# A change to a kernel

A Trainium2 kernel in Tile for eight cores. Each change is traced through the code before it is run; then its result is given, and at the end why.

## The inputs

From the reference program:

~~~python
D_MODEL = 1024
BATCH = 1
SEQ = 1024
DEPTH = 2
CTX_LEN = 256
GRID_W = 64
ROPE_BASE = 10000.0
Q_BLOCK = 128
RMS_EPS = 1e-6
LN_EPS = 1e-5
A_WIDTH = 512
A_KERNEL = 31
B_HEADS = 4
B_HEAD_DIM = 64
B_V_DIM = 2 * B_HEAD_DIM
B_QK_COLS = B_HEADS * 2 * B_HEAD_DIM
B_WIDTH = B_HEADS * B_V_DIM
AB_IN = 2 * A_WIDTH + 2 * B_QK_COLS + B_WIDTH
AB_OUT = A_WIDTH + B_WIDTH
C_HEADS = 16
C_NOPE = 64
C_ROPE = 32
C_V = 64
C_Q_RANK = 768
C_KV_RANK = 256
C_IN = C_Q_RANK + C_KV_RANK + C_ROPE
FFN_HIDDEN = 2816
FFN_KERNEL = 3
N_EVEN = (DEPTH + 1) // 2
N_ODD = DEPTH // 2
kernel_name = 'hybrid_conv_diffattn_mla_dit_trunk'
_drawn_inputs = setup_float32
def setup_float32(seed: int = 0) -> dict:
    key = jax.random.key(0)
    ks = iter(jax.random.split(key, 40))
    def nrm(shape, scale):
        return jax.random.normal(next(ks), shape, jnp.float32) * scale
    def gain(shape):
        return 1.0 + nrm(shape, 0.05)
    D = D_MODEL
    F = FFN_HIDDEN
    return {
        'x': nrm((BATCH, SEQ, D), 1.0),
        'c': nrm((BATCH, D), 1.0),
        'ctx': nrm((BATCH, CTX_LEN, D), 1.0),
        'c_ctx': nrm((D,), 1.0),
        'ada_w': nrm((DEPTH, D, 6 * D), 0.5 * D ** -0.5),
        'ada_b': nrm((DEPTH, 6 * D), 0.02),
        'norm_mix_pre': gain((DEPTH, D)),
        'norm_mix_post': gain((DEPTH, D)),
        'norm_ffn_pre': gain((DEPTH, D)),
        'norm_ffn_post': gain((DEPTH, D)),
        'ffn_w_up': nrm((DEPTH, D, 2 * F), D ** -0.5),
        'ffn_conv_w': nrm((DEPTH, FFN_KERNEL, F), FFN_KERNEL ** -0.5),
        'ffn_conv_b': nrm((DEPTH, F), 0.02),
        'ffn_w_down': nrm((DEPTH, F, D), F ** -0.5),
        'ab_w_in': nrm((N_EVEN, D, AB_IN), D ** -0.5),
        'a_conv_w': nrm((N_EVEN, A_KERNEL, A_WIDTH), A_KERNEL ** -0.5),
        'a_conv_b': nrm((N_EVEN, A_WIDTH), 0.02),
        'a_ln_g': gain((N_EVEN, A_WIDTH)),
        'a_ln_b': nrm((N_EVEN, A_WIDTH), 0.02),
        'b_lambda': nrm((N_EVEN, 4, B_HEAD_DIM), 0.1),
        'b_subln': gain((N_EVEN, B_V_DIM)),
        'ab_w_out': nrm((N_EVEN, AB_OUT, D), AB_OUT ** -0.5),
        'c_w_in': nrm((N_ODD, D, C_IN), D ** -0.5),
        'c_q_norm': gain((N_ODD, C_Q_RANK)),
        'c_kv_norm': gain((N_ODD, C_KV_RANK)),
        'c_w_uq': nrm((N_ODD, C_Q_RANK, C_HEADS * (C_NOPE + C_ROPE)), C_Q_RANK ** -0.5),
        'c_w_ukv': nrm((N_ODD, C_KV_RANK, C_HEADS * (C_NOPE + C_V)), C_KV_RANK ** -0.5),
        'c_w_out': nrm((N_ODD, C_HEADS * C_V, D), (C_HEADS * C_V) ** -0.5),
    }
def setup_float32(seed=0):
    import zlib
    import numpy as np
    out = dict(_drawn_inputs(seed))
    spreads = {}
    factors = {'norm_mix_pre': 3.671,
     'norm_ffn_post': 2.856,
     'ffn_conv_b': 7.992,
     'a_conv_b': 7.653,
     'a_ln_g': 5.226,
     'a_ln_b': 8.0,
     'b_lambda': 7.274,
     'b_subln': 3.791,
     'c_q_norm': 8.0,
     'c_kv_norm': 3.805}
    for name, (base, spread) in spreads.items():
        noise = np.random.default_rng([zlib.crc32(name.encode()), seed]).standard_normal(out[name].shape)
        drawn = base * np.exp(spread * noise) if base else spread * noise
        out[name] = jnp.asarray(drawn.astype(out[name].dtype))
    for name, factor in factors.items():
        out[name] = (out[name] * factor).astype(out[name].dtype)
    return out
def setup_inputs():
    return {k: jnp.asarray(v).astype(jnp.bfloat16) for k, v in setup_float32(0).items()}
~~~

## The kernel

This version passes the check below. Parts that the changes do not touch are left out, as marked.

~~~python
import numpy as np
import concourse.bass as bass
import concourse.tile as tile
from concourse import mybir
BF = mybir.dt.bfloat16
F32 = mybir.dt.float32
HF = mybir.dt.float16
ACTF = mybir.ActivationFunctionType
ALU = mybir.AluOpType
AX = mybir.AxisListType
P = 128
GROUPS = [list(range(8))]
RMS_EPS = 1e-6
LN_EPS = 1e-5
LAMBDA_INIT = 0.2
def input_shard_spec():
    return {}
def rope_tables(dim, pos_rows, pos_cols):
    half = dim // 4
    inv = 10000.0 ** (-np.arange(half, dtype=np.float64) / half)
    ar = inv[:, None] * pos_rows[None, :]
    ac = inv[:, None] * pos_cols[None, :]
    ang = np.concatenate([ar, ar, ac, ac], axis=0)
    return np.cos(ang).astype(np.float32), np.sin(ang).astype(np.float32)
def rot_matrix(dim):
    half = dim // 4
    m = np.zeros((dim, dim), np.float32)
    for base in (0, dim // 2):
        for i in range(half):
            m[base + half + i, base + i] = -1.0
            m[base + i, base + half + i] = 1.0
    return m
def kernel(tc, ins, outs):
    nc = tc.nc
    out = outs[0]
    pid = nc.partition_id()
    tok = np.arange(1024)
    cos0, sin0 = rope_tables(64, tok // 64, tok % 64)
    tab0 = nc.inline_tensor(np.stack([np.concatenate([cos0, cos0]), np.concatenate([sin0, sin0])], 1).astype(np.float16), name="rope0")
    cos1, sin1 = rope_tables(32, tok // 64, tok % 64)
    t1 = np.tile(np.stack([cos1, sin1], 1).reshape(32, 2, 8, 128).transpose(2, 0, 1, 3), (1, 4, 1, 1))
    tab1 = nc.inline_tensor(np.ascontiguousarray(t1), name="rope1")
    r0 = np.zeros((128, 128), np.float32)
    r0[:64, :64] = rot_matrix(64)
    r0[64:, 64:] = rot_matrix(64)
    r1 = np.kron(np.eye(4, dtype=np.float32), rot_matrix(32))
    cst = nc.inline_tensor(np.concatenate([np.eye(128, dtype=np.float32), r0, r1], 1), name="csts")
    em = np.ones((8, 2), np.float32)
    em[0, 0] = 0.0
    em[7, 1] = 0.0
    emt = nc.inline_tensor(em, name="edge_mask")
    from contextlib import ExitStack
    with ExitStack() as es:
        body(tc, nc, ins, out, pid, tab0, tab1, cst, emt, es)
def body(tc, nc, ins, out, pid, tab0, tab1, cst, emt, es):
    cp = es.enter_context(tc.sbuf_pool(name="cp", bufs=1))
    wp = es.enter_context(tc.sbuf_pool(name="wp", bufs=7))
    pp = es.enter_context(tc.psum_pool(name="pp", bufs=2))
    uid = [0]
    def nm(s):
        uid[0] += 1
        return f"{s}_{uid[0]}"
    def ps_mm():
        return pp.tile([P, 512], F32, tag="mm", bufs=3, name=nm("mm"))
    def ps_mx():
        return pp.tile([P, 512], F32, tag="mx", bufs=2, name=nm("mx"))
    def ps_o():
        return pp.tile([P, 512], F32, tag="o", bufs=2, name=nm("o"))
    def ps_t(dt=F32):
        return pp.tile([P, 512] if dt == F32 else [P, 1024], dt, tag="t", bufs=1, name=nm("t"))
    WS = 4224
    def wslot():
        return wp.tile([P, WS], BF, tag="w", name=nm("w"))
    def wslot2():
        return wqp.tile([P, WS], BF, tag="w2", bufs=3, name=nm("v"))
    def act(o, i, f, **k):
        nc.scalar.activation(o, i, f, **k)
    def tables(name):
        tc.keep_in_program_order(nc.scalar.preload_act_table_set(name))
    LNEXP, SILU = "natural_log_exp_and_others", "silu_and_others"
    tables(LNEXP)
    pin = tc.keep_in_program_order
    def coll(outt, send, pattern, key):
        with tc.collective(replica_groups=GROUPS, shared_outs=[outt], sems=1) as cc:
            (recv,) = cc.sems
            kw = {key: pattern}
            inc = cc.remote_dma_broadcast_einops(outt, send, remote_sem=recv, **kw)
            cc.wait_inc(recv, 16, acquire=[outt])
    cstf = cp.tile([P, 384], F32, name="cstf")
    nc.scalar.dma_start(out=cstf[:], in_=cst[:])
    cstb = cp.tile([P, 384], BF, name="cstb")
    nc.vector.tensor_copy(cstb[:], cstf[:])
    cst16 = cp.tile([P, 384], HF, name="cst16")
    nc.vector.tensor_copy(cst16[:], cstf[:])
    ident = cstb[:, 0:128]
    ident16 = cst16[:, 0:128]
    identf = cstf[:, 0:128]
    rot0 = cst16[:, 128:256]
    rot1 = cst16[:, 256:384]
    ones = cp.tile([P, 128], BF, name="ones")
    nc.vector.memset(ones[:], 1.0)
    eps_r = cp.tile([P, 1], F32, name="eps_r")
    nc.vector.memset(eps_r[:], RMS_EPS)
    onesf = cp.tile([P, 128], F32, name="onesf")
    nc.vector.memset(onesf[:], 1.0)
    crow = cp.tile([2, 128], BF, name="crow")
    nc.sync.dma_start(out=crow[0:1, :], in_=ins["c"][:, bass.ds(pid * 128, 128)])
    nc.sync.dma_start(out=crow[1:2, :], in_=ins["c_ctx"][bass.ds(pid * 128, 128)].unsqueeze(0))
    vrow = cp.tile([P, 5, 128], BF, name="vrow")
    nc.vector.memset(vrow[:], 0.0)
    lrow = cp.tile([16, 64], BF, name="lrow")
    VOFF = {}
    def vload(eng, key, t, r, src, n):
        eng.dma_start(out=vrow[r:r + n, t, :], in_=src)
        VOFF[key] = t * 128 + r
    vload(nc.scalar, "ada_b", 0, 0, ins["ada_b"][:, :].rearrange("l (a b) -> (l a) b", b=128), 96)
    vload(nc.scalar, "mix_pre", 0, 96, ins["norm_mix_pre"][:, :].rearrange("l (a b) -> (l a) b", b=128), 16)
    vload(nc.scalar, "mix_post", 0, 112, ins["norm_mix_post"][:, :].rearrange("l (a b) -> (l a) b", b=128), 16)
    def ada_src(l, c0, n):
        return ins["ada_w"][l, bass.ds(pid * 128, 128), c0:c0 + n]
    edge = cp.tile([P, 2], F32, name="edge")
    nc.gpsimd.dma_start(out=vrow[0:1, 4, 0:64], in_=ins["a_conv_b"][:, bass.ds(pid * 64, 64)])
    nc.gpsimd.dma_start(out=vrow[0:1, 4, 64:128], in_=ins["a_conv_b"][:, bass.ds(pid * 64, 64)])
    VOFF["acb"] = 512
    nc.gpsimd.dma_start(out=vrow[1:32, 4, 0:64], in_=ins["a_conv_w"][0, :, bass.ds(pid * 64, 64)])
    nc.gpsimd.dma_start(out=vrow[1:32, 4, 64:128], in_=ins["a_conv_w"][0, :, bass.ds(pid * 64, 64)])
    VOFF["acw"] = 513
    def more_vloads():
        g = nc.gpsimd
        g = nc.sync
        vload(g, "ffn_pre", 1, 0, ins["norm_ffn_pre"][:, :].rearrange("l (a b) -> (l a) b", b=128), 16)
        vload(g, "ffn_post", 1, 16, ins["norm_ffn_post"][:, :].rearrange("l (a b) -> (l a) b", b=128), 16)
        vload(g, "cb", 1, 32, ins["ffn_conv_b"][:, :].rearrange("l (a b) -> (l a) b", b=128), 44)
        vload(g, "subln", 1, 76, ins["b_subln"][:, :], 1)
        vload(g, "qn", 1, 77, ins["c_q_norm"][0].rearrange("(a b) -> a b", b=128), 6)
        vload(g, "kvn", 1, 83, ins["c_kv_norm"][0].rearrange("(a b) -> a b", b=128), 2)
        for l in range(2):
            vload(g, f"cw{l}", 2 + l, 0, ins["ffn_conv_w"][l].rearrange("k (a b) -> (k a) b", b=128), 66)
        g.dma_start(out=lrow[0:8, :], in_=ins["a_ln_g"][0].rearrange("(a b) -> a b", b=64))
        g.dma_start(out=lrow[8:16, :], in_=ins["a_ln_b"][0].rearrange("(a b) -> a b", b=64))
        g.dma_start(out=edge[:], in_=emt[bass.ds(pid, 1), :].to_broadcast([P, 2]))
    pb_cm = tc.sbuf_pool(name="pb", bufs=1)
    pb = pb_cm.__enter__()
    pa_cm = tc.sbuf_pool(name="pa", bufs=1)
    pa = pa_cm.__enter__()
    MS = {mybir.EngineType.Activation, mybir.EngineType.DVE, mybir.EngineType.SP, mybir.EngineType.Pool}
    ms_cm = tc.manual_schedule(engines=MS)
    ms_cm.__enter__()
    C0 = 166
    xres = cp.tile([P, 8, C0], F32, name="xres")
    xa = pa.tile([P, 1024], BF, name="xa")
    xb = pa.tile([38, 1024], BF, name="xb")
    nc.sync.dma_start(out=xa[:], in_=ins["x"][0, bass.ds(pid * 128, 128), :])
    nc.sync.dma_start(out=xb[0:32, :], in_=ins["ctx"][0, bass.ds(pid * 32, 32), :])
    adaA = wslot()[:, 0:2048]
    nc.sync.dma_start(out=adaA, in_=ada_src(0, 0, 2048))
    win = pa.tile([P, 8, 384], BF, name="win")
    wsrc = ins["ab_w_in"][0].rearrange("(k p) n -> p k n", p=128)
    adasA = cp.tile([P, 32], F32, name="adasA")
    for dst, off, n in ((0, 1024 + pid * 64, 64), (64, 1536 + pid * 64, 64), (256, pid * 64, 64), (320, 512 + pid * 64, 64)):
        nc.sync.dma_start(out=win[:, :, dst:dst + n], in_=wsrc[:, :, bass.ds(off, n)])
    nc.sync.dma_start(out=win[:, :, 128:256], in_=wsrc[:, :, bass.ds(2048 + (pid // 2) * 128, 128)])
    cT = cp.tile([P, 2], BF, name="cT")
    pt = ps_t(BF)
    nc.tensor.transpose(pt[:, 0:2], crow[:, :], ident[0:2, 0:2])
    csig = cp.tile([P, 2], F32, name="csig")
    nc.vector.tensor_scalar(csig[:], pt[:, 0:2], -1.0, 80.0, op0=ALU.mult, op1=ALU.min)
    act(csig[:], csig[:], ACTF.Exp)
    nc.vector.tensor_scalar(csig[:], csig[:], 1.0, None, op0=ALU.add)
    nc.vector.reciprocal(csig[:], csig[:])
    nc.vector.tensor_tensor(cT[:], pt[:, 0:2], csig[:], op=ALU.mult)
    mods = [{}, {}]
    M0, M1 = mods
    def ada_mm(ps, tiles):
        for j, w in enumerate(tiles):
            nc.tensor.matmul(ps[:, 2 * j:2 * j + 2], lhsT=w, rhs=cT[:], start=True, stop=True)
    def ada_post(raw, lms, key):
        n = 16 * len(lms)
        tot = cp.tile([P, n], F32, name=f"adat{key}")
        nc.vector.tensor_reduce(tot[:], raw[:].rearrange("p r f -> p f r"), axis=AX.X, op=ALU.add)
        for j, (l, m) in enumerate(lms):
            mod = cp.tile([P, 8, 2], F32, name=f"mod{l}{m}")
            nc.vector.tensor_tensor(mod[:], tot[:, 16 * j:16 * j + 16].rearrange("p (a v) -> p a v", v=2),
                                    vcol("ada_b", l * 48 + m * 8, 8).unsqueeze(2).to_broadcast([P, 8, 2]), op=ALU.add)
            if m in (0, 3):
                mods[l]["b1" if m == 0 else "b2"] = mod
            else:
                nme, g, plus = {1: ("s1", "mix_pre", 1.0), 2: ("g1", "mix_post", 0.0), 4: ("s2", "ffn_pre", 1.0), 5: ("g2", "ffn_post", 0.0)}[m]
                t = cp.tile([P, 8, 2], F32, name=f"{nme}_{l}")
                nc.vector.scalar_tensor_tensor(t[:], mod[:], plus, vcol(g, l * 8, 8).unsqueeze(2).to_broadcast([P, 8, 2]), op0=ALU.add, op1=ALU.mult)
                mods[l][nme] = t
    ps = ps_o()
    ada_mm(ps, [adaA[:, j * 128:(j + 1) * 128] for j in range(16)])
    rawA = cp.tile([P, 8, 32], F32, name="rawA")
    ssq = pa.tile([P, 2], F32, name="ssq")
    nc.vector.memset(ssq[:, 1:2], 1.0)
    rst = pa.tile([P, 2], F32, name="rst")
    xn = pa.tile([P, 1024], HF, name="xn")
    xnc = pa.tile([32, 1024], HF, name="xnc")
    hsend = pa.tile([P, 8, 160], HF, name="hsend")
    hx = [pa.tile([P, 8, 4, 160], HF, name=f"hx{i}") for i in range(2)]
    hc = pa.tile([P, 8, 256], HF, name="hc")
    act(xn[:], xa[:], ACTF.Square, accum_out=ssq[:, 0:1])
    nc.vector.scalar_tensor_tensor(xnc[:], xb[0:32], 1.0, xb[0:32], op0=ALU.mult, op1=ALU.mult, accum_out=ssq[0:32, 1:2])
    nc.vector.tensor_scalar(rst[:], ssq[:], 1.0 / 1024, RMS_EPS, op0=ALU.mult, op1=ALU.add)
# ... lines 206 to 210 left out
    ptx = pp.tile([P, 1024], HF, tag="mm", bufs=3, name="ptx")
    ptc = pp.tile([P, 1024], HF, tag="mm", bufs=3, name="ptc")
# ... lines 213 to 216 left out
    vT = cp.tile([P, 544], F32, name="vT")
# ... lines 218 to 223 left out
    for i in range(2):
        ks = slice(4 * i, 4 * i + 4)
        nc.vector.tensor_copy(hsend[:, ks, 0:128], ptx[:].rearrange("p (k t) -> p k t", t=128)[:, ks])
        act(hsend[:, ks, 128:160], ptc[:, 0:256].rearrange("p (k t) -> p k t", t=32)[:, ks], ACTF.Copy)
    with tc.collective(replica_groups=GROUPS, shared_outs=[rawA[:], hx[0][:], hx[1][:]], sems=3) as cc:
        cc.remote_dma_broadcast_einops(rawA[:], adasA[:], remote_sem=cc.sems[0], repeat="R p f -> S p R f")
        for i in range(2):
            cc.remote_dma_broadcast_einops(hx[i][:], hsend[:, 4 * i:4 * i + 4, :], remote_sem=cc.sems[1 + i], repeat="R p k f -> S p R k f")
        cc.wait_inc(cc.sems[0], 16, acquire=[rawA[:]])
        for i in range(2):
            cc.wait_inc(cc.sems[1 + i], 16, acquire=[hx[i][:]])
    rope = pa.tile([P, 2, 1024], HF, name="rope")
    nc.vector.tensor_copy(rope[0:1, 0, 0:1], hsend[0:1, 0, 0:1])
    nc.sync.dma_start(out=rope[:], in_=tab0[:])
    nc.sync.dma_start(out=xb[32:34, :], in_=ins["x"][0, bass.ds((pid * 128 + 1022) % 1024, 2), :])
    nc.sync.dma_start(out=xb[34:36, :], in_=ins["x"][0, bass.ds((pid * 128 + 128) % 1024, 2), :])
    nc.sync.dma_start(out=xb[36:37, :], in_=ins["ctx"][0, bass.ds((pid * 32 + 255) % 256, 1), :])
    nc.sync.dma_start(out=xb[37:38, :], in_=ins["ctx"][0, bass.ds((pid * 32 + 32) % 256, 1), :])
    more_vloads()
    def xh(c0, n, k):
        if c0 == 0 and n == 256:
            return hx[k // 4][:, :, k % 4, 128:160]
        if c0 < 256:
            return hc[:, k, c0:c0 + n]
        r = (c0 - 256) // 128
        h = hx[k // 4]
        return h[:, r, k % 4, 0:128] if n == 128 else h[:, r:r + n // 128, k % 4, 0:128]
    def vcol(key, i=0, n=1):
        o = VOFF[key] + i
        return vT[:, o:o + n]
    wx = pa.tile([P, 8, 384], HF, name="wx")
    wc = pa.tile([P, 8, 384], HF, name="wc")
    b1b = pa.tile([P, 8, 2], HF, name="b1b")
# ... lines 257 to 266 left out
    qab = pb.tile([P, 2, 2], F32, name="qab")
    qsc = pb.tile([P, 1], F32, name="qsc")
# ... lines 269 to 272 left out
    vbias = pa.tile([P, 2, 128], F32, name="vbias")
# ... lines 274 to 279 left out
    diag = pb.tile([P, 31, 128], HF, name="diag")
    for t in range(31):
        nc.gpsimd.tensor_scalar(diag[:, t, :], ident16, vcol("acw", t), 1.0, op0=ALU.mult, op1=ALU.mult)
    segs = [(256, 512, wx, 0), (768, 512, wx, 0), (0, 256, wc, 1)]
    u = pb.tile([P, 700], HF, name="u")
    nc.vector.memset(u[:], 0.0)
    for c0, n, w, v in segs:
# ... lines 287 to 290 left out
        sg = pa.tile([64, 512], F32, tag="sg", bufs=2, name=nm("sg"))
        act(sg[:, 0:n], gp[64:128, 0:n], ACTF.Sigmoid, bias=qab[64:128, 1, v:v + 1])
        def glu(dst, a, b):
            nc.vector.scalar_tensor_tensor(dst, gp[0:64, a:b], qab[0:64, 1, v:v + 1], sg[:, a:b], op0=ALU.add, op1=ALU.mult)
# ... lines 295 to 304 left out
    qT = pb.tile([P, 1280], HF, name="qT")
    kT = pb.tile([P, 1280], HF, name="kT")
    nc.vector.memset(qT[64:128, :], 0.0)
    nc.vector.memset(kT[64:128, :], 0.0)
    nc.gpsimd.memset(kT[64:65, :], 1.0)
    for c0, n, w, v in segs:
        ps = ps_mm()
# ... lines 312 to 316 left out
        else:
            raw = pa.tile([P, 512], HF, tag="raw", bufs=2, name=nm("raw"))
# ... lines 319 to 321 left out
            ta = pa.tile([P, 512], F32, tag="ta", bufs=2, name=nm("ta"))
            tb = pa.tile([P, 512], F32, tag="tb", bufs=2, name=nm("tb"))
            rc = rope[:, 0, c0 - 256:c0 - 256 + 512]
            rs = rope[:, 1, c0 - 256:c0 - 256 + 512]
            nc.gpsimd.tensor_tensor(ta[:], raw[:], rc, op=ALU.mult)
            nc.vector.tensor_tensor(tb[:], pr[:], rs, op=ALU.mult)
            nc.vector.tensor_tensor(qT[0:64, c0:c0 + n], ta[0:64, :], tb[0:64, :], op=ALU.add)
            nc.vector.tensor_tensor(kT[0:64, c0:c0 + n], ta[64:128, :], tb[64:128, :], op=ALU.add)
    usend = pb.tile([64, 8, C0], HF, name="usend")
    osend = pb.tile([P, 8, C0], HF, name="osend")
    pin(nc.gpsimd.memset(usend[:], 0.0))
    nc.gpsimd.memset(osend[:], 0.0)
    acb = vcol("acb")
    conv_x_ps, conv_c_ps = ps_o(), ps_o()
    taps = [(conv_x_ps, 0, 512, t) for t in range(31)] + [(conv_c_ps, 542, 128, t) for t in range(31)]
    def conv_taps(n):
        for ps, c0, w, t in taps[:n]:
            nc.tensor.matmul(ps[:, 0:w], lhsT=diag[:, t, :], rhs=u[:, c0 + t:c0 + t + w], start=(t == 0), stop=(t == 30))
        del taps[:n]
    def conv_out():
        for h in range(2):
            act(usend[:, 4 * h:4 * h + 4, 133:165], conv_c_ps[64 * h:64 * h + 64, 0:128].rearrange("p (a b) -> p a b", b=32),
                ACTF.Identity, bias=acb[64 * h:64 * h + 64])
            act(usend[:, 4 * h:4 * h + 4, 2:130], conv_x_ps[64 * h:64 * h + 64, :].rearrange("p (a b) -> p a b", b=128),
                ACTF.Identity, bias=acb[64 * h:64 * h + 64])
    def halos(t):
        nc.gpsimd.tensor_copy(t[:, 1:8, 0:2], t[:, 0:7, 128:130])
        nc.gpsimd.tensor_copy(t[:, 0:7, 130:132], t[:, 1:8, 2:4])
        nc.gpsimd.tensor_copy(t[:, 1:8, 132:133], t[:, 0:7, 164:165])
        nc.gpsimd.tensor_copy(t[:, 0:7, 165:166], t[:, 1:8, 133:134])
    def interleave(*gens):
        gens = [g for g in gens if g is not None]
        while gens:
            for g in list(gens):
                if next(g, 1) == 1:
                    gens.remove(g)
    def g_rowmax(pool, qsl, ksl, rp, qt_n, chunks, qcol0, dst_row):
        nch = len(chunks)
        nms = []
        for qi in range(qt_n):
            pmx = pool.tile([P, 3], F32, tag="pm", bufs=4, name=nm("pm"))
            nmx = pool.tile([P, 1], HF, tag="nmx", bufs=8, name=nm("nmx"))
# ... lines 364 to 376 left out
    def pipeline(blocks, rm, ex, pv, before=(), extra={}):
# ... lines 378 to 392 left out
    CH = [(0, 512), (512, 512), (1024, 256)]
    def g_exp0(qcol0, qt_n, kts, bi):
        eT = eTs[bi % 2]
        nq = qt_n * 128
        for kt in range(kts):
            ps = ps_mm()
            nc.tensor.matmul(ps[:, 0:nq], lhsT=kT[:, kt * 128:(kt + 1) * 128], rhs=qT[:, qcol0:qcol0 + nq], start=True, stop=True)
            act(eT[:, kt, 0:nq], ps[:, 0:nq], ACTF.Exp)
            yield 0
    def rm0(qcol0, qt_n, kts):
        return g_rowmax(pb, qT, kT, 64, qt_n, CH if kts == 10 else [(0, 256)], qcol0, qT[64:65, qcol0:qcol0 + qt_n * 128])
    def g_pv0(qcol0, qt_n, kts, bi):
        eT = eTs[bi % 2]
        for qi in range(qt_n):
# ... lines 407 to 413 left out
            on = pb.tile([P, 128], HF, tag="on", bufs=3, name=nm("on"))
# ... lines 415 to 424 left out
    eTs = [pb.tile([P, 10, 512], HF, tag="eT", bufs=2, name=nm("eT")) for _ in range(2)]
    urecv = pb.tile([64, 8, C0], HF, name="urecv")
    adasB = pb.tile([P, 160], F32, name="adasB")
    rawB = pb.tile([P, 8, 160], F32, name="rawB")
    def ada_b():
        psB = ps_o()
        ada_mm(psB, adaB)
        nc.vector.tensor_copy(adasB[:], psB[:, 0:160])
        coll(rawB[:], adasB[:], "R p f -> S p R f", "repeat")
    adaB = []
    def gate(w, src):
        nc.gpsimd.tensor_copy(w[0:1, 0:1], src)
    for l, c0, n in ((0, 2048, 4096), (1, 0, 3072), (1, 3072, 3072)):
        w = wslot()
# ... lines 439 to 441 left out
    rz0 = pb.tile([P, 10], F32, name="rz0")
    BL0 = [(256, 2, 10), (512, 4, 10), (1024, 2, 10), (0, 2, 2)]
    va = pb.tile([P, 10, 129], HF, name="va")
# ... lines 445 to 447 left out
    def g_v():
        for i in range(10):
            w, v = (wc, 1) if i < 2 else (wx, 0)
            ps = ps_mx()
            for k in range(8):
                nc.tensor.matmul(ps[:, 0:128], lhsT=xh(i * 128, 128, k), rhs=w[:, k, 128:256], start=(k == 0), stop=(k == 7))
            nc.vector.tensor_tensor(va[:, i, 0:128], ps[:, 0:128], vbias[:, v, :], op=ALU.add)
            yield 0
    def g_taps():
        while taps:
            conv_taps(6)
            yield 0
# ... lines 460 to 462 left out
    halos(usend)
    coll(urecv[:], usend[:], "R p S f -> S p R f", "rearrange")
    pt = ps_t(BF)
    for k in range(8):
        nc.tensor.transpose(pt[:, k * 128:(k + 1) * 128], xa[:, k * 128:(k + 1) * 128], ident)
    pin(nc.vector.tensor_copy(xres[:, :, 2:130], pt[:].rearrange("p (k t) -> p k t", t=128)))
    pt = ps_t(BF)
    for k in range(8):
        nc.tensor.transpose(pt[:, k * 38:(k + 1) * 38], xb[:, k * 128:(k + 1) * 128], ident[0:38, 0:38])
# ... lines 472 to 480 left out
    lT = cp.tile([64, 16], F32, name="lT")
    pt = ps_t(BF)
    nc.tensor.transpose(pt[0:64, 0:16], lrow[:, :], ident[0:16, 0:16])
    nc.vector.tensor_copy(lT[:], pt[0:64, 0:16])
# ... lines 485 to 489 left out
    lamt = cp.tile([P, 4, 64], BF, name="lamt")
    nc.sync.dma_start(out=lamt[:], in_=ins["b_lambda"][:, :, :].to_broadcast([P, 4, 64]))
    lamp = cp.tile([P, 2, 64], F32, name="lamp")
    pin(nc.vector.tensor_tensor(lamp[:], lamt[:, 0:4:2, :], lamt[:, 1:4:2, :], op=ALU.mult))
    lams = cp.tile([P, 2], F32, name="lams")
    nc.vector.tensor_reduce(lams[:], lamp[:], axis=AX.X, op=ALU.add)
    act(lams[:], lams[:], ACTF.Exp)
    nlam = cp.tile([P, 1], F32, name="nlam")
    nc.vector.tensor_tensor(nlam[:], lams[:, 1:2], lams[:, 0:1], op=ALU.subtract)
    nc.vector.tensor_scalar(nlam[:], nlam[:], -LAMBDA_INIT, None, op0=ALU.add)
    sub8 = cp.tile([P, 1], F32, name="sub8")
    nc.vector.tensor_scalar(sub8[:], vcol("subln"), 1.0 - LAMBDA_INIT, None, op0=ALU.mult)
    yaT = pm.tile([P, 4, C0], HF, name="yaT")
    usq = pm.tile([64, 8, C0], BF, name="usq")
    mu = pm.tile([64, C0], F32, name="mu")
    var = pm.tile([64, C0], F32, name="var")
    un = pm.tile([64, 8, C0], F32, name="un")
    def g_ln():
# ... lines 508 to 522 left out
        for a in range(0, 8, 2):
            e = nc.vector if a % 4 else nc.gpsimd
            e.tensor_tensor(un[:, a:a + 2], urecv[:, a:a + 2], mu[:].unsqueeze(1).to_broadcast([64, 2, C0]), op=ALU.subtract)
            e.tensor_tensor(un[:, a:a + 2], un[:, a:a + 2], var[:].unsqueeze(1).to_broadcast([64, 2, C0]), op=ALU.mult)
# ... lines 527 to 533 left out
    orecv = pb.tile([P, 8, C0], HF, name="orecv")
    coll(orecv[:], osend[:], "R p S f -> S p R f", "rearrange")
    ada_post(rawB, [(0, m) for m in range(2, 6)] + [(1, m) for m in range(6)], "B")
    tables(SILU)
# ... lines 538 to 540 left out
    def load_rows(src, kts, n, per, g=None, alt=()):
        tiles = []
        for a in range(0, kts, per):
            m = min(per, kts - a)
            w = wslot2() if a // per in alt else wslot()
            v = w[:, 0:m * n].rearrange("p (k n) -> p k n", n=n)
            if g is not None:
                gate(w, g)
            nc.sync.dma_start(out=v, in_=src[:, a:a + m, :])
            tiles.append(v)
        return lambda k: tiles[k // per][:, k % per, :]
# ... lines 552 to 565 left out
    def load_down(l, alt):
        return load_rows(ins["ffn_w_down"][l].rearrange("(k p) n -> p k n", p=128), 22, 1024, 4, alt=alt)
    wo0 = load_rows(ins["ab_w_out"][0].rearrange("(k p) n -> p k n", p=128), 8, 1024, 4, g=rawA[0:1, 0, 0:1])
    def rstd_from(pool, ps, C, inv_n):
        r = pool.tile([P, C], F32, tag="rstd", bufs=2, name=nm("rstd"))
        act(r[:], ps, ACTF.Ln, scale=inv_n, bias=eps_r[:])
        act(r[:], r[:], ACTF.Exp, scale=-0.5)
        return r
    GRP = ((0, 2), (2, 4), (4, 6))
    PGRP = ((6, 7), (7, 8))
    def warm(src, n):
        ps = ps_o()
        w = src.shape[-1]
        for _ in range(n):
            nc.tensor.matmul(ps[:, 0:w], lhsT=ones[:], rhs=src, start=True, stop=True)
    def post_norm(pool, C, segs_, mm_emit, g, resid):
        yg = pool.tile([P, 8, C], F32, tag="yg", name=nm("yg"))
        sq = pool.tile([P, 8, C], BF, tag="sq", bufs=2, name=nm("sq"))
        st = ps_t()
        def stat(m):
            nc.tensor.matmul(st[:, 0:C], lhsT=ones[:], rhs=sq[:, m, :], start=(m == 0), stop=(m == 7))
# ... lines 587 to 596 left out
        sq2 = pool.tile([P, 8, C], BF, tag="sq", bufs=2, name=nm("sq"))
        st2 = ps_mx()
        for grp, e in ((GRP, nc.vector), (PGRP, nc.gpsimd)):
            for a, b in grp:
                e.tensor_tensor(yg[:, a:b, :], yg[:, a:b, :], r[:].unsqueeze(1).to_broadcast([P, b - a, C]), op=ALU.mult)
# ... lines 602 to 608 left out
    def pre_norm(pool, C, segs_, s, b_, resid, h, st2, masks=()):
        r = rstd_from(pool, st2[:, 0:C], C, 1.0 / 1024)
        t = pool.tile([P, 8, C], F32, tag="yg", name=nm("pn"))
# ... lines 612 to 621 left out
    def ffn_up(pool, l, C, h, g_out, up):
        cw, cb = f"cw{l}", l * 22
        tables(SILU)
        for j in range(22):
            ps = ps_mm() if j % 5 in (0, 2, 4) else ps_mx()
            for s in (1, 0):
                for k in range(8):
                    nc.tensor.matmul(ps[:, s * 256:s * 256 + C], lhsT=up(s, j, k), rhs=h[:, k, :], start=(k == 0), stop=(k == 7))
            gt = ps[:, 256:256 + C]
            a = pool.tile([P, C - 2], F32, tag="cva", bufs=3, name=nm("cva"))
            act(a[:], gt[:, 1:C - 1], ACTF.Identity, scale=vcol(cw, 22 + j), bias=vcol("cb", cb + j))
            nc.vector.scalar_tensor_tensor(a[:], gt[:, 0:C - 2], vcol(cw, j), a[:], op0=ALU.mult, op1=ALU.add)
            nc.vector.scalar_tensor_tensor(a[:], gt[:, 2:C], vcol(cw, 44 + j), a[:], op0=ALU.mult, op1=ALU.add)
            act(a[:], a[:], ACTF.Silu)
            nc.vector.tensor_tensor(g_out[:, j, :], ps[:, 1:C - 1], a[:], op=ALU.mult)
        tables(LNEXP)
    accs = [ps_mm() for _ in range(3)]
    def acc0(m):
        return accs[m // 3][:, (m % 3) * C0:(m % 3) * C0 + C0]
# ... lines 641 to 643 left out
    yd = pm.tile([P, 4, C0], F32, name="yd")
    ydq = pm.tile([P, 4, C0], BF, name="ydq")
    rs = pm.tile([P, 4, C0], F32, name="rs")
    ybT = pm.tile([P, 4, C0], HF, name="ybT")
# ... lines 648 to 658 left out
    def mm_out0(m):
        if m % 3 == 0:
            for m2 in range(m, min(m + 3, 8)):
                for k in range(4, 8):
                    nc.tensor.matmul(acc0(m2), lhsT=wo0(k)[:, m2 * 128:(m2 + 1) * 128], rhs=ybT[:, k - 4, :], start=False, stop=(k == 7 and m2 in (2, 5, 7)))
        return acc0(m)
    st2 = post_norm(pm, C0, SEG0, mm_out0, M0["g1"], xres)
    up0 = load_up(0, (2, 3, 4), [rawA[0:1, 0, 0:1]] * 5 + [rawB[0:1, 0, 0:1]] * 3)
    h0 = cp.tile([P, 8, C0], HF, name="h0")
# ... lines 668 to 673 left out
    hid0 = p2.tile([P, 22, G0], BF, name="hid0")
    ffn_up(p2, 0, C0, h0, hid0, up0)
    dn0 = load_down(0, (0, 1, 2))
    def mm_dn0(m):
        ps = ps_o()
        for k in range(22):
            nc.tensor.matmul(ps[:, 0:G0], lhsT=dn0(k)[:, m * 128:(m + 1) * 128], rhs=hid0[:, k, :], start=(k == 0), stop=(k == 21))
        return ps[:, 0:G0]
    SEGG = [(0, 132, 0), (132, 164, 1)]
    st2 = post_norm(p2, G0, SEGG, mm_dn0, M0["g2"], xres[:, :, 1:165])
    h1 = p2.tile([P, 8, G0], HF, name="h1")
    pre_norm(p2, G0, SEGG, M1["s1"], M1["b1"], xres[:, :, 1:165], h1, st2)
    XS, CS = slice(1, 129), slice(132, 164)
    ci_w = load_rows(ins["c_w_in"][0].rearrange("(k p) n -> p k n", p=128), 8, 1056, 4)
    wqd = load_rows(ins["c_w_uq"][0].rearrange("(k p) n -> p k n", p=128), 6, 1536, 2)
    wkvd = p2.tile([P, 2, 2, 128], BF, name="wkvd")
    kvsrc = ins["c_w_ukv"][0].rearrange("(k p) n -> p k n", p=128)
    for h in range(2):
        for c in range(2):
            nc.sync.dma_start(out=wkvd[:, :, c, h * 64:(h + 1) * 64], in_=kvsrc[:, :, bass.ds(pid * 256 + (h * 128 + c * 64), 64)])
    wo1 = load_rows(ins["c_w_out"][0].rearrange("(k p) n -> p k n", p=128), 8, 1024, 4)
    rp1 = p2.tile([P, 2, 128], F32, name="rp1")
    nc.sync.dma_start(out=rp1[:], in_=tab1[bass.ds(pid, 1), :, :, :].rearrange("a p c t -> (a p) c t"))
    cosb, sinb = rp1[:, 0, :], rp1[:, 1, :]
    qn8 = p2.tile([P, 6], F32, name="qn8")
    nc.vector.tensor_scalar(qn8[:], vcol("qn", 0, 6), 0.125, None, op0=ALU.mult)
    wqn = p2.tile([P, 6, 16, 64], HF, name="wqn")
    wqr = p2.tile([P, 6, 16, 32], HF, name="wqp")
    for k in range(6):
        wv_ = wqd(k).rearrange("p (h c) -> p h c", c=96)
        nc.gpsimd.tensor_scalar(wqr[:, k], wv_[:, :, 64:96], qn8[:, k:k + 1], 1.0, op0=ALU.mult, op1=ALU.mult)
        nc.gpsimd.tensor_scalar(wqn[:, k], wv_[:, :, 0:64], qn8[:, k:k + 1], 1.0, op0=ALU.mult, op1=ALU.mult)
    wkv = p2.tile([P, 2, 2, 128], HF, name="wkv")
    for j in range(2):
        nc.gpsimd.tensor_scalar(wkv[:, j], wkvd[:, j], vcol("kvn", j), 1.0, op0=ALU.mult, op1=ALU.mult)
    qps = [ps_mm(), ps_mm()]
    cqq = p2.tile([P, 6, 128], BF, name="cqq")
    stq = ps_t()
    cq = p2.tile([P, 6, 128], HF, name="cq")
    def qcol(j):
        return qps[j // 4][:, (j % 4) * 128:(j % 4) * 128 + 128]
    for j in range(6):
        for k in range(8):
            nc.tensor.matmul(qcol(j), lhsT=ci_w(k)[:, j * 128:(j + 1) * 128], rhs=h1[:, k, XS], start=(k == 0), stop=(k == 7))
        if j in (1, 3, 5):
            pair = qps[j // 4][:, (j % 4) * 128 - 128:(j % 4) * 128 + 128]
            act(cqq[:, j - 1:j + 1, :].rearrange("p a b -> p (a b)"), pair, ACTF.Square)
            nc.vector.tensor_copy(cq[:, j - 1:j + 1, :].rearrange("p a b -> p (a b)"), pair)
    lps = ps_mx()
    for j in range(2):
        for k in range(8):
            nc.tensor.matmul(lps[:, j * 256:j * 256 + G0], lhsT=ci_w(k)[:, 768 + j * 128:768 + (j + 1) * 128], rhs=h1[:, k, :], start=(k == 0), stop=(k == 7))
    for j in range(6):
        nc.tensor.matmul(stq[:, 0:128], lhsT=ones[:], rhs=cqq[:, j, :], start=(j == 0), stop=(j == 5))
    latq = p2.tile([P, 2, G0], BF, name="latq")
    lpv = lps[:].rearrange("p (j t) -> p j t", j=2)
    act(latq[:], lpv[:, :, 0:G0], ACTF.Square)
    kps = ps_mx()
    for k in range(8):
        nc.tensor.matmul(kps[64:96, 0:G0], lhsT=ci_w(k)[:, 1024:1056], rhs=h1[:, k, :], start=(k == 0), stop=(k == 7))
    rq = rstd_from(p2, stq[:, 0:128], 128, 1.0 / 768)
    stk = ps_o()
    for j in range(2):
        nc.tensor.matmul(stk[:, 0:G0], lhsT=ones[:], rhs=latq[:, j, :], start=(j == 0), stop=(j == 1))
    rk = rstd_from(p2, stk[:, 0:G0], G0, 1.0 / 256)
    rq2 = p2.tile([P, 2, 128], F32, name="rq2")
    lats = p2.tile([P, 3, 160], HF, name="lats")
    nc.gpsimd.memset(lats[:, 2, :], 0.0)
    kraw = p2.tile([P, 128], HF, name="kraw")
    act(kraw[64:96, :], kps[64:96, XS], ACTF.Copy)
    nc.vector.tensor_tensor(lats[:, 0:2, 0:128], lpv[:, :, XS], rk[:, XS].unsqueeze(1).to_broadcast([P, 2, 128]), op=ALU.mult)
    nc.vector.tensor_tensor(lats[:, 0:2, 128:160], lpv[:, :, CS], rk[:, CS].unsqueeze(1).to_broadcast([P, 2, 32]), op=ALU.mult)
    act(lats[64:96, 2, 128:160], kps[64:96, CS], ACTF.Copy)
    pr = ps_o()
    nc.tensor.matmul(pr[64:96, 0:128], lhsT=rot1[64:96, 64:96], rhs=kraw[64:96, :], start=True, stop=True)
    kta = p2.tile([P, 128], F32, name="kta")
    ktb = p2.tile([P, 128], F32, name="ktb")
    nc.vector.tensor_tensor(kta[64:96, :], kps[64:96, XS], cosb[64:96], op=ALU.mult)
    nc.vector.tensor_tensor(ktb[64:96, :], pr[64:96, 0:128], sinb[64:96], op=ALU.mult)
    nc.vector.tensor_tensor(lats[64:96, 2, 0:128], kta[64:96, :], ktb[64:96, :], op=ALU.add)
    lat = p2.tile([P, 8, 480], HF, name="lat")
    coll(lat[:], lats[:].rearrange("p j t -> p (j t)"), "R p f -> S p R f", "repeat")
    latv = lat[:].rearrange("p r (j t) -> p j r t", j=3)
    qsend = p2.tile([96, 8, 2, 128], HF, name="qsend")
    pps = ps_mm()
    for g in range(4):
        for k in range(6):
            nc.tensor.matmul(pps[:, g * 128:(g + 1) * 128], lhsT=wqr[:, k, 4 * g:4 * g + 4, :].rearrange("p h c -> p (h c)"), rhs=cq[:, k, :], start=(k == 0), stop=(k == 5))
    nc.vector.tensor_tensor(rq2[:], rp1[:], rq[:].unsqueeze(1).to_broadcast([P, 2, 128]), op=ALU.mult)
    qraw = p2.tile([P, 512], HF, name="qraw")
    act(qraw[:], pps[:], ACTF.Copy)
    ppv = pps[:].rearrange("p (g t) -> p g t", t=128)
    qa = p2.tile([P, 4, 128], F32, name="qa")
    nc.vector.tensor_tensor(qa[:], ppv, rq2[:, 0:1, :].to_broadcast([P, 4, 128]), op=ALU.mult)
    nps = []
    for b in range(2):
        ps = ps_mm()
        nps.append(ps)
        for j in range(4):
            pair = 4 * b + j
            for k in range(6):
                nc.tensor.matmul(ps[:, j * 128:(j + 1) * 128], lhsT=wqn[:, k, 2 * pair:2 * pair + 2, :].rearrange("p h c -> p (h c)"), rhs=cq[:, k, :], start=(k == 0), stop=(k == 5))
        if b == 0:
            prq = ps_mx()
            nc.tensor.matmul(prq[:], lhsT=rot1, rhs=qraw[:], start=True, stop=True)
            qb = p2.tile([P, 4, 128], F32, name="qb")
            nc.vector.tensor_tensor(qb[:], prq[:].rearrange("p (g t) -> p g t", t=128), rq2[:, 1:2, :].to_broadcast([P, 4, 128]), op=ALU.mult)
            qpe = p2.tile([P, 4, 128], HF, name="qpe")
            nc.vector.tensor_tensor(qpe[:], qa[:], qb[:], op=ALU.add)
            for q4 in range(4):
                dst = qsend[64:96, q4 // 2:8:2, q4 % 2, :]
                act(dst, qpe[32 * q4:32 * q4 + 32], ACTF.Copy)
        pv_ = ps[:].rearrange("p (j t) -> p j t", t=128)
        for i in range(2):
            nc.vector.tensor_tensor(qsend[0:64, 4 * b:4 * b + 4, i, :], pv_[64 * i:64 * i + 64], rq[64 * i:64 * i + 64].unsqueeze(1).to_broadcast([64, 4, 128]), op=ALU.mult)
    qq = p2.tile([P, 2, 1024], HF, name="qq")
    nc.gpsimd.memset(qq[96:128, :, :], 0.0)
    coll(qq[0:96].rearrange("p h (r t) -> p h r t", t=128), qsend[:], "R p S h t -> S p h R t", "rearrange")
    kk = [p2.tile([P, 1280], HF, name=f"kk{i}") for i in range(2)]
    for i in range(2):
        nc.gpsimd.memset(kk[i][96:128, :], 0.0)
        nc.gpsimd.memset(kk[i][96:97, :], 1.0)
    for i in range(2):
        nc.vector.tensor_copy(kk[i][64:96, :].rearrange("p (r t) -> p r t", r=8), latv[64:96, 2])
    kev = []
    for c0, r0, rn in ((0, 0, 3), (480, 3, 3), (960, 6, 2)):
        ps = ps_mm()
        n = rn * 160
        for j in range(2):
            nc.tensor.matmul(ps[:, 0:n], lhsT=wkv[:, j, 0, :], rhs=latv[:, j, r0:r0 + rn, :], start=(j == 0), stop=(j == 1))
        kev.append((ps, c0, n))
    for e, (ps, c0, n) in enumerate(kev):
        if e == 1:
            act(kk[0][0:64, c0:c0 + n], ps[0:64, 0:n], ACTF.Copy)
        else:
            nc.vector.tensor_copy(kk[0][0:64, c0:c0 + n], ps[0:64, 0:n])
    for ps, c0, n in kev:
        act(kk[1][0:64, c0:c0 + n], ps[64:128, 0:n], ACTF.Copy)
    v1 = p2.tile([P, 10, 2, 65], HF, name="v1")
    nc.gpsimd.memset(v1[:, :, :, 64:65], 1.0)
    latf = p2.tile([P, 2, 1280], HF, name="latf")
    nc.gpsimd.tensor_copy(latf[:].rearrange("p j (r t) -> p j r t", r=8), latv[:, 0:2])
    def g_v1():
        for kt in range(10):
            ps = ps_o()
            for j in range(2):
                nc.tensor.matmul(ps[:, 0:128], lhsT=latf[:, j, kt * 128:(kt + 1) * 128], rhs=wkv[:, j, 1, :], start=(j == 0), stop=(j == 1))
            act(v1[:, kt, :, 0:64], ps[:, 0:128].rearrange("p (h c) -> p h c", c=64), ACTF.Copy)
            yield 0
    SC1 = 8.0 * 96.0 ** -0.5
    o1send = p2.tile([P, 8, 130], HF, name="o1send")
    nc.gpsimd.memset(o1send[:, 0:1, 0:1], 0.0)
    nc.gpsimd.memset(o1send[:, 7:8, 129:130], 0.0)
    on1 = p2.tile([P, 8, 128], HF, name="on1")
    eTq = [p2.tile([P, 10, 512], HF, name="eTq"), wqn[:].rearrange("p k h c -> p (k h c)")[:, 0:5120].rearrange("p (k q) -> p k q", k=10)]
    def rm1(i, q0, nq):
        return g_rowmax(p2, qq[:, i, :], kk[i], 96, nq, CH, q0, qq[96:97, i, q0:q0 + nq * 128])
    def g_exp1(i, q0, nq, bi):
        eT = eTq[bi % 2]
        n = nq * 128
        for kt in range(10):
            ps = ps_mm()
            nc.tensor.matmul(ps[:, 0:n], lhsT=kk[i][:, kt * 128:(kt + 1) * 128], rhs=qq[:, i, q0:q0 + n], start=True, stop=True)
            act(eT[:, kt, 0:n], ps[:, 0:n], ACTF.Exp, scale=SC1)
            yield 0
    def g_pv1(i, q0, nq, bi):
        eT = eTq[bi % 2]
        for qi in range(nq):
            po = ps_o()
            for kt in range(10):
                nc.tensor.matmul(po[:, 0:65], lhsT=eT[:, kt, qi * 128:(qi + 1) * 128], rhs=v1[:, kt, i, :], start=(kt == 0), stop=(kt == 9))
                if kt % 4 == 3:
                    yield 0
            t = q0 // 128 + qi
            rz = rz1[:, 8 * i + t:8 * i + t + 1]
            nc.vector.reciprocal(rz, po[:, 64:65])
            act(on1[:, t, i * 64:(i + 1) * 64], po[:, 0:64], ACTF.Identity, scale=rz)
            yield 0
            if i == 1:
                pt = ps_t()
                nc.tensor.matmul(pt[:, 0:128], lhsT=on1[:, t, :], rhs=ident16, start=True, stop=True)
                nc.vector.tensor_copy(o1send[:, t, 1:129], pt[:, 0:128])
                yield 0
    rz1 = p2.tile([P, 16], F32, name="rz1")
    pipeline([(0, 0, 2), (0, 256, 3), (0, 640, 3), (1, 0, 3), (1, 384, 3), (1, 768, 2)], rm1, g_exp1, g_pv1, extra={0: g_v1})
    nc.gpsimd.tensor_copy(o1send[:, 1:8, 0:1], o1send[:, 0:7, 128:129])
    nc.gpsimd.tensor_copy(o1send[:, 0:7, 129:130], o1send[:, 1:8, 1:2])
    o1 = p2.tile([P, 8, 130], HF, name="o1")
    coll(o1[:], o1send[:], "R p S f -> S p R f", "rearrange")
    C1 = 130
    def mm_out1(m):
        ps = ps_o()
        for k in range(8):
            nc.tensor.matmul(ps[:, 0:C1], lhsT=wo1(k)[:, m * 128:(m + 1) * 128], rhs=o1[:, k, :], start=(k == 0), stop=(k == 7))
        return ps[:, 0:C1]
    x1 = xres[:, :, 1:131]
    SEG1 = [(0, C1, 0)]
    st2 = post_norm(p2, C1, SEG1, mm_out1, M1["g1"], x1)
    up1 = load_up(1, (5, 6, 7), [qq[0:1, 0, 0:1]] * 8)
    h2 = cp.tile([P, 8, C1], HF, name="h2")
    pre_norm(p2, C1, SEG1, M1["s2"], M1["b2"], x1, h2, st2, masks=(((0, 1), 0), ((129, 130), 1)))
    p2_cm.__exit__(None, None, None)
    p3 = es.enter_context(tc.sbuf_pool(name="p3", bufs=1))
    xtok = p3.tile([P, 1024], F32, name="xtok")
    grow = p3.tile([P, 1024], F32, name="grow")
    hid1 = p3.tile([P, 22, 128], BF, name="hid1")
    ffn_up(p3, 1, C1, h2, hid1, up1)
    dn1 = load_down(1, (2, 3, 4))
    for q in range(2):
        pt = ps_t()
        for k in range(4):
            nc.tensor.transpose(pt[:, k * 128:(k + 1) * 128], xres[:, 4 * q + k, 2:130], identf)
        nc.vector.tensor_copy(xtok[:, q * 512:(q + 1) * 512], pt[:])
        pt = ps_t()
        for k in range(4):
            dg = p3.tile([P, 128], F32, tag="dg", bufs=2, name=nm("dg"))
            nc.vector.tensor_scalar(dg[:], identf, M1["g2"][:, 4 * q + k, 0:1], None, op0=ALU.mult)
            nc.tensor.matmul(pt[:, k * 128:(k + 1) * 128], lhsT=onesf[:], rhs=dg[:], start=True, stop=True)
        nc.vector.tensor_copy(grow[:, q * 512:(q + 1) * 512], pt[:])
    ys = []
    fs = p3.tile([P, 2], F32, name="fs")
    for q in range(2):
        ps = ps_o()
        for k in range(22):
            nc.tensor.matmul(ps[:], lhsT=hid1[:, k, :], rhs=dn1(k)[:, q * 512:(q + 1) * 512], start=(k == 0), stop=(k == 21))
        junk = p3.tile([P, 512], BF, tag="fj", bufs=2, name=nm("fj"))
        act(junk[:], ps[:], ACTF.Square, accum_out=fs[:, q:q + 1])
        ys.append(ps)
    fr = p3.tile([P, 1], F32, name="fr")
    nc.vector.tensor_tensor(fr[:], fs[:, 0:1], fs[:, 1:2], op=ALU.add)
    nc.vector.tensor_scalar(fr[:], fr[:], 1.0 / 1024, RMS_EPS, op0=ALU.mult, op1=ALU.add)
    act(fr[:], fr[:], ACTF.Ln)
    act(fr[:], fr[:], ACTF.Exp, scale=-0.5)
    fin = p3.tile([P, 1024], BF, name="fin")
    for q in range(2):
        sl = slice(q * 512, (q + 1) * 512)
        t = p3.tile([P, 512], F32, tag="ft", bufs=2, name=nm("ft"))
        nc.vector.scalar_tensor_tensor(t[:], ys[q][:], fr[:], grow[:, sl], op0=ALU.mult, op1=ALU.mult)
        nc.vector.tensor_tensor(fin[:, sl], t[:], xtok[:, sl], op=ALU.add)
    fall = p3.tile([P, 8, 1024], BF, name="fall")
    coll(fall[:], fin[:], "R p f -> S p R f", "repeat")
    nc.sync.dma_start(out=out[0].rearrange("(r p) d -> p r d", p=128), in_=fall[:])
~~~

## The check

Each version is built for the chip and then run in the instruction-level simulator with its race detector on. The run must end, and the outputs must be finite and agree with the reference within bounds. A version can fail by a data race, a semaphore race, a deadlock, NaN or inf, wrong values, a read of memory that it has not written, or a refusal by the build. The simulator fills memory that was never written with NaN and refuses most reads of bytes that still belong to an earlier tile. Tile gives a tile its slot at its first write; tiles of one tag take their slots in the order in which the code first writes them, while other ready work may be reordered; a deadlock over slots is found when the kernel is built.

## Change 1, to the kernel above

~~~diff
--- before.py
+++ after.py
@@ -2,6 +2,8 @@
 import concourse.bass as bass
 import concourse.tile as tile
 from concourse import mybir
+from concourse.libnrt import PhysicalAddress
+from concourse.replica_groups import get_dma_mask_from_physical, logical_to_physical_core_id
 BF = mybir.dt.bfloat16
 F32 = mybir.dt.float32
 HF = mybir.dt.float16
@@ -911,5 +913,15 @@
         nc.vector.scalar_tensor_tensor(t[:], ys[q][:], fr[:], grow[:, sl], op0=ALU.mult, op1=ALU.mult)
         nc.vector.tensor_tensor(fin[:, sl], t[:], xtok[:, sl], op=ALU.add)
     fall = p3.tile([P, 8, 1024], BF, name="fall")
-    coll(fall[:], fin[:], "R p f -> S p R f", "repeat")
+    with tc.collective(replica_groups=GROUPS, shared_outs=[fall[:]], sems=1) as cc:
+        for arm in tc.SwitchCoreId([mybir.EngineType.Pool]):
+            r = arm.logical % 8
+            root = logical_to_physical_core_id(arm.logical - r, arm.node_id_4)
+            pa = PhysicalAddress.from_phys(root)
+            cc.remote_dma(fall[:, r, :], fin[:], remote_sem=cc.sems[0], pid=pa.pnc, routing_id=pa.rid,
+                          dma_engine_mask=get_dma_mask_from_physical(arm.pa.phys, root))
+            if r == 0:
+                peers = [logical_to_physical_core_id(arm.logical + q, arm.node_id_4) for q in range(8)]
+                total = sum(bin(get_dma_mask_from_physical(q, root)).count("1") for q in peers)
+                cc.wait_inc(cc.sems[0], total, acquire=[fall[:]])
     nc.sync.dma_start(out=out[0].rearrange("(r p) d -> p r d", p=128), in_=fall[:])
~~~

### Trace

1. The diff, hunk by hunk.
 - Imports: `PhysicalAddress`, `get_dma_mask_from_physical` and `logical_to_physical_core_id` are added. No memory is touched.
 - Tail: `coll(fall[:], fin[:], "R p f -> S p R f", "repeat")` is replaced by an explicit `tc.collective` with one semaphore and `shared_outs=[fall[:]]`. A Pool-only `SwitchCoreId` has one arm per core. Each arm sends `fin` [128, 1024] BF into `fall[:, r, :]` of one core, `root`. The arm with `r == 0` also waits for `total` and acquires `fall`.
 - The name `pa` is rebound. The last output DMA is unchanged.

2. Name check. `pa` was the pool from `pa = pa_cm.__enter__()`. It is now also a `PhysicalAddress`, in the same function `body`. Does any later line or late-running closure allocate from `pa`? After the hunk, only `nc.sync.dma_start(out=out[0]...)` is left. `xh`, `glu` and the generators have run by then. Pool exit goes through `pa_cm`, a different name. `r` inside `rstd_from` is that function's own local. The rebinding harms nothing in the printed lines.

3. Addresses by arm.
 - Arm `logical = 0`: `r = 0`, and `root` is the physical id of logical 0. It writes its own `fall[:, 0, :]`, bytes 0 to 2047 of each partition's 16384.
 - Arm 3: `r = 3`, `arm.logical - r = 0`, the same root. It writes `fall[:, 3, :]`, bytes 6144 to 8191, on core 0.
 - Arm 7: `r = 7`, the same root, bytes 14336 to 16383 on core 0.

 The eight slices are disjoint and cover all of core 0's `fall`. Source and destination are both [128, 1024] BF, 2 KiB per partition, so no cast and no partition step in a later dimension arises.

4. Semaphore on core 0. Could the wait pass early, or never? `total` adds the bit count of `get_dma_mask_from_physical(q, root)` for q = 0 to 7. Each sender passes `get_dma_mask_from_physical(arm.pa.phys, root)` for its own transfer, so the summands are the masks actually used, provided each masked engine posts one increment. The Trainium skill's DMA page says each participating engine's last descriptor is a strongly ordered +1 that lands after that engine's data, which matches a count by engine. The old helper waited for 16 over eight senders, or two per sender; two-bit masks would give the same 16. All of this collective's increments of `cc.sems[0]` on core 0 come from its eight sends, and the wait asks for their whole sum. No subset of senders can satisfy it.

5. Local ordering on core 0. The final DMA is on SP and the wait is in a Pool arm. `acquire=[fall[:]]` marks `fall` as received at that wait, and the SP DMA reads `fall`, so the dependency is tracked from that acquire. The sends read `fin`, written by `nc.vector.tensor_tensor(fin[:, sl], ...)` for q = 0 and 1, in columns 0 to 511 and 512 to 1023. Those are tracked writes to `fin` and precede the sends. On core 0 the chain is producer, send, total, SP DMA.

6. The same two lines on core 3. The arm sends to core 0 and then skips the `if r == 0:` block, so it emits no wait. That removes no needed wait by itself, since no send increments core 3's copy of the semaphore: all eight `remote_dma` calls carry `pid=pa.pnc` of the root. A hang on cores 1 to 7 therefore does not follow from these lines.

7. Who writes `fall` on core 3? In the old line, the pattern "R p f -> S p R f" with `repeat` sent every core's `fin` to every receiver S, so each core's `fall` was filled with 8 × 2 KiB per partition. In the new code the only writers are the eight `remote_dma` calls, all aimed at core 0. No memset, copy or DMA in the printed lines writes `fall` on cores 1 to 7, and even a core's own row r is not stored locally.

8. Who reads it there? `nc.sync.dma_start(out=out[0].rearrange("(r p) d -> p r d", p=128), in_=fall[:])` stands outside the switch and outside any condition, so all eight cores execute it. Core 1 reads 128 × 16384 bytes of its own `fall`, none of them written. Core 4 and core 7 do likewise. Only core 0 reads full rows.

9. What lies in those bytes? `fall` comes from `p3`, opened after `p2_cm.__exit__`. Its 16 KiB per partition may lie over bytes that tiles of the closed pool had written, or over bytes never written. In the first case the bytes still belong to an earlier tile and the read is refused; in the second they hold the NaN fill. Could the `shared_outs` declaration supply data on a non-root core? It names the destination that peers may write; a declaration moves no bytes. If the read were let through, NaN or stale bytes would go to `out` on seven cores.

10. Could a core other than 0 be harmless because its output is not looked at? The output of one core may be all that is compared, and the change seems to count on that. The read still occurs on every core, and a read of unwritten memory can be a failure by itself, whatever is compared afterwards. Whether a DMA read of such bytes is caught at the read or only in the output is not shown by the printed lines.

11. Race check. On core 0 the remote writes go to disjoint slices and the SP read follows the acquire. On cores 1 to 7 there is no write to collide with the SP read. The left-out bodies (`pipeline`, `post_norm`, `pre_norm` and the others) are not touched and do not mention `fall` by any printed argument. Space is unchanged, as no tile is added.

12. Weighing. Core 0 appears complete: slices, count and acquire agree. Cores 1 to 7 run the unconditional output DMA from a tile that nothing writes there, on every schedule. The forecast is a read of memory never written, or still holding an earlier tile's data, at the last `nc.sync.dma_start`. NaN in the output is the nearest alternative. A pass would remain possible only if the reads and outputs of the seven other cores go unexamined.

Verdict before the run: it reads memory that it has not written, or goes out of bounds (chance of passing: 30 in 100).

### Result

The version read memory that it had not written, or went out of bounds.

~~~text
concourse.bass_interp.WorkerFailure: Worker process crashed during simulation: 6 (exit code 1)
Worker 6 raised RuntimeError: Attempt to read data for sbuf tensor fall_4124 (id: 327) accessed memory that's potentially conflicting with
- wkvd_2329 (line 691, id: 196)
- rp1_2338 (line 697, id: 199)
- qn8_2340 (line 700, id: 200)
~~~

## Trying a fix

Steps 8 and 9 found this fault: worker 6 is a non-root core, nothing writes its `fall_4124`, and its output DMA meets bytes still belonging to `wkvd_2329`, `rp1_2338` and `qn8_2340` of the closed pool. The repair must store from `fall` only on the gathering core.

~~~diff
--- before.py
+++ after.py
@@ -925,3 +925,5 @@
                 total = sum(bin(get_dma_mask_from_physical(q, root)).count("1") for q in peers)
                 cc.wait_inc(cc.sems[0], total, acquire=[fall[:]])
-    nc.sync.dma_start(out=out[0].rearrange("(r p) d -> p r d", p=128), in_=fall[:])
+    for arm in tc.SwitchCoreId([mybir.EngineType.Pool]):
+        if arm.logical % 8 == 0:
+            nc.gpsimd.dma_start(out=out[0].rearrange("(r p) d -> p r d", p=128), in_=fall[:])
~~~

Only the arm that received all eight slices now reads `fall`, and its DMA still follows the acquired count, so no core reads unowned bytes. No tile is added. The risks are that `out` stays unwritten on seven cores, which fails if their outputs are examined, that arms without instructions are refused, and that the total of the masks, hidden so far, is wrong. A pass is somewhat more likely than not. Chance of passing: 66 in 100.

The patched version passed the check.

The run confirms that storing from `fall` only on the root satisfies the check; the patched version was not run on a chip. The patch cures the fault and keeps the gather to one core. It gives up any store to `out` on the other seven, and moves the root's store from the SP queue to Pool. The pass shows that this check does not need the seven other cores' `out`; a program that reads `out` on one of them would not find the result there. "The repair must store from `fall` only on the gathering core" is too strong: giving the other cores' `fall` defined bytes would also remove the bad read.

## Why change 1 failed

The rule is the simulator's: most reads of bytes that still belong to an earlier tile are refused, the output DMA's read of `fall` here among them, on every core that makes it. Before the change, the `repeat` broadcast pushed each sender's `fin` to all receivers, so each core's `fall` was filled before its store. After it, `cc.wait_inc` under `if r == 0:` only declares a count. It writes no bytes, and the padding at the join lets the other cores' store go ahead.

Chip, not run: by the code, seven cores of the failing version would send stale SBUF bytes to `out`. Core 0's copy is complete. Whether that harms a run depends on whether those seven outputs are used, which is not printed.

The trace in hindsight. Steps 7 to 9 decided it. Step 9 left open "bytes that tiles of the closed pool had written, or over bytes never written"; for worker 6 the message settles the first. Step 10's doubt, whether such a DMA read "is caught at the read or only in the output", is settled too for bytes of an earlier tile: at the read. Step 4's engine count, "provided each masked engine posts one increment", rested on a guess about the mask; the failing run does not test it, but the patched version keeps the same `total` and passes. Steps 5 and 6 reach true conclusions but treat `cc.wait_inc` as a wait that runs in the root's Pool arm. It executes nothing there: in the failing version the SP DMA after the join waits for the total, and cores 1 to 7 do not hang because the join pads their count, a reason that step 6 does not give.

To carry over. When a broadcast is narrowed to a send to one root, check each later read of the destination that the cores which no longer receive still execute, and ask which instruction there writes those bytes first.
